# Feed-forward weight path: seven-product quad selection per block, DMA-accumulated low parts and product order

A Trainium2 kernel in Tile, reviewed for correctness before it was run.

## The reference

~~~python
import jax, jax.numpy as jnp
from jax import lax
import numpy as np
D_MODEL = 2048
BATCH = 1
SEQ = 256
DEPTH = 1
D_MIX = D_MODEL
D_LRU = D_MIX // 2
D_RET = D_MIX - D_LRU
LRU_BLOCKS = 8
LRU_BLOCK_W = D_LRU // LRU_BLOCKS
CONV_W = 4
LRU_C = 8.0
RET_HEADS = 8
RET_HD = D_RET // RET_HEADS
CHUNK = 128
ROPE_BASE = 10000.0
D_FF = ((8 * D_MODEL + 3 * 256 - 1) // (3 * 256)) * 256
EPS = 1e-6
SPLITS = (D_LRU, 2 * D_LRU, 2 * D_LRU + D_RET, 2 * D_LRU + 2 * D_RET, 2 * D_LRU + 3 * D_RET)
D_IN = 2 * D_LRU + 4 * D_RET
kernel_name = "hymba_rglru_retention_hybrid"
def rmsnorm(x, w):
    xf = x.astype(jnp.float32)
    y = xf * lax.rsqrt(jnp.mean(xf * xf, axis=-1, keepdims=True) + EPS)
    return (y * w.astype(jnp.float32)).astype(x.dtype)
def causal_depthwise_conv(x, w, b):
    S = x.shape[1]
    xp = jnp.pad(x, ((0, 0), (CONV_W - 1, 0), (0, 0)))
    y = b
    for tap in range(CONV_W):
        y = y + xp[:, tap:tap + S, :] * w[tap]
    return y
def rg_lru(u, wa, ba, wx, bx, lam):
    B, S, _ = u.shape
    uf = u.astype(jnp.float32)
    ub = uf.reshape(B, S, LRU_BLOCKS, LRU_BLOCK_W)
    r = jax.nn.sigmoid(jnp.einsum('bsnc,ncd->bsnd', ub, wa.astype(jnp.float32)).reshape(B, S, D_LRU) + ba)
    i = jax.nn.sigmoid(jnp.einsum('bsnc,ncd->bsnd', ub, wx.astype(jnp.float32)).reshape(B, S, D_LRU) + bx)
    log_a = LRU_C * r * jax.nn.log_sigmoid(lam.astype(jnp.float32))
    a = jnp.exp(log_a)
    b = jnp.sqrt(-jnp.expm1(2.0 * log_a)) * (i * uf)
    def combine(left, right):
        a1, b1 = left
        a2, b2 = right
        return a1 * a2, a2 * b1 + b2
    _, h = lax.associative_scan(combine, (a, b), axis=1)
    return h.astype(u.dtype)
def rope(t, cos, sin):
    half = t.shape[-1] // 2
    t1, t2 = t[..., :half], t[..., half:]
    c = cos[None, :, None, :]
    s = sin[None, :, None, :]
    return jnp.concatenate([t1 * c - t2 * s, t1 * s + t2 * c], axis=-1)
def retention(q, k, v, g, gn_w):
    B, S, _ = q.shape
    H, Dh, C = RET_HEADS, RET_HD, CHUNK
    N = S // C
    f32 = jnp.float32
    pos = jnp.arange(S, dtype=f32)
    inv_freq = ROPE_BASE ** (-jnp.arange(0, Dh, 2, dtype=f32) / Dh)
    ang = pos[:, None] * inv_freq[None, :]
    cos, sin = jnp.cos(ang), jnp.sin(ang)
    qh = rope(q.astype(f32).reshape(B, S, H, Dh), cos, sin)
    kh = rope(k.astype(f32).reshape(B, S, H, Dh), cos, sin) * (Dh ** -0.5)
    vh = v.astype(f32).reshape(B, S, H, Dh)
    qc = qh.reshape(B, N, C, H, Dh)
    kc = kh.reshape(B, N, C, H, Dh)
    vc = vh.reshape(B, N, C, H, Dh)
    log_gamma = jnp.log1p(-jnp.exp2(-5.0 - jnp.arange(H, dtype=f32)))
    idx = jnp.arange(C)
    diff = idx[:, None] - idx[None, :]
    causal = diff >= 0
    decay = jnp.where(causal[None], jnp.exp(log_gamma[:, None, None] * jnp.where(causal, diff, 0)[None].astype(f32)), 0.0)
    scores = jnp.einsum('bnqhd,bnkhd->bnhqk', qc, kc) * decay[None, None]
    inner = jnp.einsum('bnhqk,bnkhe->bnqhe', scores, vc)
    zeta = jnp.exp(log_gamma[None, :] * (C - 1 - idx).astype(f32)[:, None])
    kv = jnp.einsum('bnkhd,bnkhe->bnhde', kc * zeta[:, :, None], vc)
    chunk_decay = jnp.exp(log_gamma * C)[:, None, None]
    def step(R, kv_n):
        return R * chunk_decay + kv_n, R
    _, R_prev = lax.scan(step, jnp.zeros((B, H, Dh, Dh), f32), jnp.moveaxis(kv, 1, 0))
    R_prev = jnp.moveaxis(R_prev, 0, 1)
    xi = jnp.exp(log_gamma[None, :] * (idx + 1).astype(f32)[:, None])
    cross = jnp.einsum('bnqhd,bnhde->bnqhe', qc * xi[:, :, None], R_prev)
    o = (inner + cross).reshape(B, S, H, Dh)
    mu = jnp.mean(o, axis=-1, keepdims=True)
    var = jnp.mean(jnp.square(o - mu), axis=-1, keepdims=True)
    on = ((o - mu) * lax.rsqrt(var + EPS)).reshape(B, S, D_RET) * gn_w.astype(f32)
    return (jax.nn.silu(g.astype(f32)) * on).astype(q.dtype)
def setup_inputs(seed: int = 0) -> dict:
    key = jax.random.key(seed)
    ks = jax.random.split(key, 20)
    f32 = jnp.float32
    def nrm(k, shape, scale):
        return jax.random.normal(k, shape, f32) * scale
    u = jax.random.uniform(ks[8], (DEPTH, D_LRU), f32, 0.9, 0.999)
    s = u ** (1.0 / LRU_C)
    lru_lambda = jnp.log(s) - jnp.log1p(-s)
    return {
        "x": nrm(ks[0], (BATCH, SEQ, D_MODEL), 1.0),
        "ln1_w": 1.0 + nrm(ks[1], (DEPTH, D_MODEL), 0.02),
        "w_in": nrm(ks[2], (DEPTH, D_MODEL, D_IN), D_MODEL ** -0.5),
        "conv_w": nrm(ks[3], (DEPTH, CONV_W, D_LRU), CONV_W ** -0.5),
        "conv_b": nrm(ks[4], (DEPTH, D_LRU), 0.01),
        "gate_a_w": nrm(ks[5], (DEPTH, LRU_BLOCKS, LRU_BLOCK_W, LRU_BLOCK_W), LRU_BLOCK_W ** -0.5),
        "gate_a_b": nrm(ks[6], (DEPTH, D_LRU), 0.01),
        "gate_x_w": nrm(ks[7], (DEPTH, LRU_BLOCKS, LRU_BLOCK_W, LRU_BLOCK_W), LRU_BLOCK_W ** -0.5),
        "gate_x_b": nrm(ks[9], (DEPTH, D_LRU), 0.01),
        "lru_lambda": lru_lambda,
        "ret_gn_w": 1.0 + nrm(ks[10], (DEPTH, D_RET), 0.02),
        "w_out": nrm(ks[11], (DEPTH, D_MIX, D_MODEL), D_MIX ** -0.5),
        "ln2_w": 1.0 + nrm(ks[12], (DEPTH, D_MODEL), 0.02),
        "w_ffn_gate": nrm(ks[13], (DEPTH, D_MODEL, D_FF), D_MODEL ** -0.5),
        "w_ffn_up": nrm(ks[14], (DEPTH, D_MODEL, D_FF), D_MODEL ** -0.5),
        "w_ffn_down": nrm(ks[15], (DEPTH, D_FF, D_MODEL), D_FF ** -0.5),
        "final_norm_w": 1.0 + nrm(ks[16], (D_MODEL,), 0.02),
    }
def reference(x, ln1_w, w_in, conv_w, conv_b, gate_a_w, gate_a_b, gate_x_w, gate_x_b,
              lru_lambda, ret_gn_w, w_out, ln2_w, w_ffn_gate, w_ffn_up, w_ffn_down, final_norm_w):
    h = x
    for l in range(DEPTH):
        u = rmsnorm(h, ln1_w[l])
        proj = jnp.einsum('bsd,de->bse', u, w_in[l])
        lru_x, lru_g, q, k, v, ret_g = jnp.split(proj, SPLITS, axis=-1)
        lru_x = causal_depthwise_conv(lru_x, conv_w[l], conv_b[l])
        y_lru = rg_lru(lru_x, gate_a_w[l], gate_a_b[l], gate_x_w[l], gate_x_b[l], lru_lambda[l])
        y_lru = y_lru * jax.nn.gelu(lru_g)
        y_ret = retention(q, k, v, ret_g, ret_gn_w[l])
        y = jnp.concatenate([y_lru, y_ret], axis=-1)
        h = h + jnp.einsum('bse,ed->bsd', y, w_out[l])
        u = rmsnorm(h, ln2_w[l])
        ff = jax.nn.silu(jnp.einsum('bsd,df->bsf', u, w_ffn_gate[l])) * jnp.einsum('bsd,df->bsf', u, w_ffn_up[l])
        h = h + jnp.einsum('bsf,fd->bsd', ff, w_ffn_down[l])
    return rmsnorm(h, final_norm_w)
_drawn_inputs = setup_inputs
def setup_inputs(seed=0):
    import zlib
    import numpy as np
    out = dict(_drawn_inputs(seed))
    spreads = {}
    factors = {'ln1_w': 2.929,
     'conv_b': 9.048,
     'gate_a_b': 64.0,
     'gate_x_b': 64.0,
     'ret_gn_w': 6.952,
     'ln2_w': 4.275,
     'final_norm_w': 8.456}
    for name, (base, spread) in spreads.items():
        noise = np.random.default_rng([zlib.crc32(name.encode()), seed]).standard_normal(out[name].shape)
        drawn = base * np.exp(spread * noise) if base else spread * noise
        out[name] = __import__('jax').numpy.asarray(drawn.astype(out[name].dtype))
    for name, factor in factors.items():
        out[name] = (out[name] * factor).astype(out[name].dtype)
    return out
~~~

## The kernel before

This version passed the check below.

~~~python
import math
from contextlib import ExitStack
import concourse.bass as bass
import concourse.tile as tile
from concourse import mybir
from concourse._compat import with_exitstack
F32 = mybir.dt.float32
F32R = mybir.dt.float32r
AF = mybir.ActivationFunctionType
ALU = mybir.AluOpType
PSUM = bass.MemoryType.PSUM
P = 128
D = 2048
S = 256
KT = D // P
DFF = 5632
FT = DFF // P
NLRU = 8
NH = 8
EPS = 1e-6
TINY = 1e-30
C_LN1, C_LN2, C_CW, C_CB, C_BA, C_BX, C_LAM, C_GN = 0, 16, 32, 64, 72, 80, 88, 96
N_SMALL = 104
SUMMED = (1, 3, 5)
SUMMED_DOWN = (2, 6, 10, 14, 18)
@with_exitstack
def tile_hymba_layer(ctx: ExitStack, tc: tile.TileContext, A: dict, out: bass.AP):
    nc = tc.nc
    v, act, pool, pe = nc.vector, nc.scalar, nc.gpsimd, nc.tensor
    cpool = ctx.enter_context(tc.tile_pool(name="consts", bufs=1))
    apool = ctx.enter_context(tc.tile_pool(name="acts", bufs=58))
    xpool = ctx.enter_context(tc.tile_pool(name="resid", bufs=10))
    rpool = ctx.enter_context(tc.tile_pool(name="raw", bufs=5))
    wpool = ctx.enter_context(tc.tile_pool(name="split", bufs=4))
    early = ctx.enter_context(ExitStack())
    epool = early.enter_context(tc.tile_pool(name="conv", bufs=2))
    tpool = early.enter_context(tc.tile_pool(name="tmp", bufs=8))
    late = []
    pmm = ctx.enter_context(tc.tile_pool(name="pmm", bufs=4, space=PSUM))
    paux = ctx.enter_context(tc.tile_pool(name="paux", bufs=4, space=PSUM))
    counter = [0]
    def nm(s):
        counter[0] += 1
        return f"{s}_{counter[0]}"
    def act_tile(name, dt=F32):
        return apool.tile([P, 512], dt, tag="act", name=nm(name))
    def late_tile(name, dt=F32):
        return late[0].tile([P, 512], dt, tag="late", name=nm(name))
    def tmp(name):
        return tpool.tile([P, S], F32, tag="tmp", name=nm(name))
    def bank(name):
        return pmm.tile([P, 512], F32, tag="mm", name=nm(name))
    def aux(name):
        return paux.tile([P, 512], F32, tag="aux", name=nm(name))
    xt = []
    for i in range(KT // 2):
        xt.append(xpool.tile([P, 512], F32, tag="xh", name=f"x_{i}"))
    small = cpool.tile([P, N_SMALL], F32, name="small")
    def xs(k):
        return xt[k // 2][:, (k % 2) * S : (k % 2) * S + S]
    ident = cpool.tile([P, P], F32, name="ident")
    ones = cpool.tile([P, P], F32, name="ones")
    eps_t = cpool.tile([P, 1], F32, name="eps_t")
    v.memset(ones, 1.0)
    v.memset(eps_t, EPS)
    warm = cpool.tile([P, 1], F32, name="warm")
    act.activation(out=warm, in_=eps_t, func=AF.Tanh)
    ps_warm = aux("warm")
    for _ in range(9):
        pe.matmul(ps_warm[:, :P], ones, ones, start=True, stop=True)
    def col(c):
        return small[:, c : c + 1]
    def split(dst_h, dst_l, src):
        act.copy(out=dst_h, in_=src)
        v.tensor_tensor(out=dst_l, in0=src, in1=dst_h.bitcast(F32), op=ALU.subtract)
    class Unit:
        def __init__(self, src, pieces=1, before=None, after=None):
            self.src, self.pieces, self.before, self.after = src, pieces, before, after
            self.h, self.l = [], []
        def load(self, j):
            raw = rpool.tile([P, 1024], F32, tag="raw", name=nm("raw"))
            h = wpool.tile([P, 1024], F32R, tag="wh", name=nm("wh"))
            l = wpool.tile([P, 1024], F32R, tag="wl", name=nm("wl"))
            n = 1024 // self.pieces
            for p in range(self.pieces):
                o = p * n
                nc.sync.dma_start(out=raw[:, o : o + n], in_=self.src[:, j * 1024 + o : j * 1024 + o + n])
                if self.before:
                    self.before(j * self.pieces + p)
            for p in range(self.pieces):
                o = p * n
                split(h[:, o : o + n], l[:, o : o + n], raw[:, o : o + n])
                if self.after:
                    self.after(j * self.pieces + p)
            self.h.append(h)
            self.l.append(l)
        def part(self, k, w, c0, cw):
            o = k * w + c0
            j, o = o // 1024, o % 1024
            return self.h[j][:, o : o + cw], self.l[j][:, o : o + cw]
    halfway = []
    program = []
    def mm_fm(ps, wh, wl, hl, first, last):
        pe.matmul(ps, wh, hl, start=first, stop=False)
        pe.matmul(ps[:, :S], wl, hl[:, :S], start=False, stop=last)
    def mm_fm1(ps, wh, wl, hl, first, last):
        pe.matmul(ps, wh, hl[:, :S], start=first, stop=False)
        pe.matmul(ps, wh, hl[:, S:], start=False, stop=False)
        pe.matmul(ps, wl, hl[:, :S], start=False, stop=last)
    def mm_tm(ps, hl, t, wh, wl, first, last):
        if isinstance(hl, tuple):
            h, l, o = hl
            ah, al = h[:, o + t * P : o + t * P + P], l[:, o + t * P : o + t * P + P]
        else:
            ah, al = hl[:, t * P : t * P + P], hl[:, S + t * P : S + t * P + P]
        pe.matmul(ps, ah, wh, start=first, stop=False)
        pe.matmul(ps, ah, wl, start=False, stop=False)
        pe.matmul(ps, al, wh, start=False, stop=last)
    def halves(ps, dst):
        act.copy(out=dst, in_=ps[:, S : 2 * S])
        v.tensor_tensor(out=dst, in0=ps[:, :S], in1=dst, op=ALU.add)
    def fm_tile(unit, acts, order, post, one=False, room=bank):
        def run():
            ps = room("fm")
            for n, k in enumerate(order):
                if n == 8 and halfway:
                    halfway.pop()()
                wh, wl = unit.part(k, P, 0, P)
                if one:
                    mm_fm1(ps[:, :S], wh, wl, acts[k], n == 0, n == len(order) - 1)
                else:
                    mm_fm(ps, wh, wl, acts[k], n == 0, n == len(order) - 1)
            post(ps)
        program.append(([unit], run))
    def tm_block(units, acts, post, together=1, split=()):
        pieces = [(0, 0, 512)] + [(1, c0, cw) for c0, cw in split or [(0, 512)]]
        ps = {}
        def mm(unit, i, k, piece):
            t, c0, cw = piece
            wh, wl = unit.part(k, 512, c0, cw)
            first, last = i == 0 and k == 0, i == len(units) - 1 and k == 3
            mm_tm(ps[piece][:, c0 : c0 + cw], acts(4 * i + k), t, wh, wl, first, last)
        def chunk(first, group):
            def run():
                if first == 0:
                    for piece in pieces:
                        ps[piece] = bank("tm")
                its = [(unit, first + n, k) for n, unit in enumerate(group) for k in range(4)]
                if first + len(group) < len(units):
                    for it in its:
                        for piece in pieces:
                            mm(*it, piece)
                    return
                for piece in pieces:
                    for it in its:
                        mm(*it, piece)
                    t, c0, cw = piece
                    post(t, ps[piece], c0, cw)
            return run
        n = len(units) - together
        for i in range(n):
            program.append(([units[i]], chunk(i, [units[i]])))
        program.append((units[n:], chunk(n, units[n:])))
    later = []
    def defer(steps, f):
        later.append([steps, f])
    def tick():
        due = []
        for e in later:
            e[0] -= 1
        due = [e for e in later if e[0] <= 0]
        for e in due:
            later.remove(e)
        for e in due:
            e[1]()
    def rsqrt_small(dst, var, scale, n):
        t0 = cpool.tile([P, n], F32, name=nm("rs0"))
        t1 = cpool.tile([P, n], F32, name=nm("rs1"))
        act.activation(out=t1, in_=var, func=AF.Sqrt, scale=scale, bias=eps_t)
        v.tensor_scalar(out=t0, in0=var, scalar1=scale, scalar2=EPS, op0=ALU.mult, op1=ALU.add)
        v.reciprocal(out=t1, in_=t1)
        v.tensor_tensor(out=t0, in0=t0, in1=t1, op=ALU.mult)
        v.tensor_tensor(out=t0, in0=t0, in1=t1, op=ALU.mult)
        v.tensor_scalar(out=t0, in0=t0, scalar1=-0.5, scalar2=1.5, op0=ALU.mult, op1=ALU.add)
        v.tensor_tensor(out=dst, in0=t0, in1=t1, op=ALU.mult)
    def rms_scale(sumsq, r_tok, r_bc, then=None):
        ps = aux("rms")
        for t in range(2):
            pe.matmul(ps[:, 2 * t : 2 * t + 2], sumsq[:, t * P : t * P + P], ones[:, 0:2], start=True, stop=True)
        rsqrt_small(r_tok, ps[:, 0:4:2], 1.0 / D, 2)
        dg = tmp("diag")
        for t in range(2):
            v.tensor_scalar(
                out=dg[:, t * P : t * P + P], in0=ident, scalar1=r_tok[:, t : t + 1], scalar2=None, op0=ALU.mult
            )
        def spread():
            ps2 = aux("rmsb")
            pe.matmul(ps2[:, :S], ones, dg, start=True, stop=True)
            act.copy(out=r_bc, in_=ps2[:, :S])
            if then:
                then()
        halfway.append(spread)
    r1_tok = cpool.tile([P, 2], F32, name="r1_tok")
    r1 = cpool.tile([P, S], F32, name="r1")
    r2_tok = cpool.tile([P, 2], F32, name="r2_tok")
    sumsq = cpool.tile([P, 512], F32, name="sumsq")
    u = [None] * KT
    def make_u(k):
        hl = act_tile("u", F32R)
        act.activation(out=hl[:, :S], in_=xs(k), func=AF.Copy, scale=col(C_LN1 + k))
        v.scalar_tensor_tensor(
            out=hl[:, S:], in0=xs(k), scalar=col(C_LN1 + k), in1=hl[:, :S].bitcast(F32),
            op0=ALU.mult, op1=ALU.subtract,
        )
        u[k] = hl
    def squares():
        for i in range(KT // 2):
            sq = act_tile("sq") if i else sumsq
            act.activation(out=sq, in_=xt[i], func=AF.Square)
            if i:
                pool.tensor_tensor(out=sumsq, in0=sumsq, in1=sq, op=ALU.add)
        pool.tensor_tensor(out=sumsq[:, :S], in0=sumsq[:, :S], in1=sumsq[:, S:], op=ALU.add)
    gw = [None] * 4
    c2 = cpool.tile([P, NLRU], F32, name="c2")
    xcs = [None] * NLRU
    xc = [None] * 4
    tt = [None] * 4
    iu = [None] * 4
    hs = [None] * 4
    def pair(lst, n, name):
        if lst[n // 2] is None:
            lst[n // 2] = act_tile(name)
        return lst[n // 2][:, (n % 2) * S : (n % 2) * S + S]
    def load_gates():
        for i in range(4):
            raw = act_tile("gw")
            nc.sync.dma_start(out=raw, in_=A["gates"][i])
            gw[i] = (act_tile("gh", F32R), act_tile("gl", F32R))
            split(gw[i][0], gw[i][1], raw)
    def lru_decay():
        lam = small[:, C_LAM : C_LAM + NLRU]
        n8 = [P, NLRU]
        al, e, q, s, p = (cpool.tile(n8, F32, name=nm("lam")) for _ in range(5))
        v.scalar_tensor_tensor(out=al, in0=lam, scalar=-1.0, in1=lam, op0=ALU.mult, op1=ALU.max)
        act.activation(out=e, in_=al, func=AF.Tanh, scale=1.0 / 16.0)
        v.tensor_scalar(out=q, in0=e, scalar1=1.0, scalar2=None, op0=ALU.add)
        v.reciprocal(out=q, in_=q)
        v.scalar_tensor_tensor(out=e, in0=e, scalar=1.0, in1=q, op0=ALU.subtract, op1=ALU.mult)
        for _ in range(3):
            v.tensor_tensor(out=e, in0=e, in1=e, op=ALU.mult)
        v.tensor_scalar(out=q, in0=e, scalar1=2.0, scalar2=None, op0=ALU.add)
        v.reciprocal(out=q, in_=q)
        v.tensor_tensor(out=q, in0=q, in1=e, op=ALU.mult)
        v.tensor_tensor(out=s, in0=q, in1=q, op=ALU.mult)
        v.tensor_scalar(out=p, in0=s, scalar1=1.0 / 19.0, scalar2=None, op0=ALU.mult)
        for m in range(8, 0, -1):
            v.scalar_tensor_tensor(out=p, in0=p, scalar=1.0 / (2 * m + 1), in1=s, op0=ALU.add, op1=ALU.mult)
        v.scalar_tensor_tensor(out=p, in0=p, scalar=1.0, in1=q, op0=ALU.add, op1=ALU.mult)
        v.tensor_scalar(out=al, in0=lam, scalar1=-1.0, scalar2=0.0, op0=ALU.mult, op1=ALU.max)
        v.scalar_tensor_tensor(out=p, in0=p, scalar=2.0, in1=al, op0=ALU.mult, op1=ALU.add)
        v.tensor_scalar(out=c2, in0=p, scalar1=4.0, scalar2=None, op0=ALU.mult)
    def lru_in(n, ps):
        xe = epool.tile([P, 260], F32, tag="xe", name=nm("xe"))
        pool.memset(xe[:, 0:3], 0.0)
        v.tensor_tensor(out=xe[:, 3 : 3 + S], in0=ps[:, :S], in1=r1, op=ALU.mult)
        c = pair(xc, n, "xc")
        act.activation(out=c, in_=xe[:, 0:S], func=AF.Identity, scale=col(C_CW + n), bias=col(C_CB + n))
        for tap in range(1, 4):
            v.scalar_tensor_tensor(
                out=c, in0=xe[:, tap : tap + S], scalar=col(C_CW + 8 * tap + n), in1=c, op0=ALU.mult, op1=ALU.add
            )
        xcs[n] = act_tile("xcs", F32R)
        split(xcs[n][:, :S], xcs[n][:, S:], c)
    def lru_gate(n):
        c = pair(xc, n, "xc")
        ps = aux("gate")
        for g in range(2):
            wh, wl = (w[:, (n % 2) * 256 + g * P : (n % 2) * 256 + g * P + P] for w in gw[n // 2])
            mm_fm1(ps[:, g * S : g * S + S], wh, wl, xcs[n], True, True)
        r, i = tmp("r"), tmp("i")
        act.activation(out=r, in_=ps[:, :S], func=AF.Sigmoid, bias=col(C_BA + n))
        act.activation(out=i, in_=ps[:, S:], func=AF.Sigmoid, bias=col(C_BX + n))
        t = pair(tt, n, "tt")
        act.activation(out=t, in_=r, func=AF.Tanh, scale=c2[:, n : n + 1])
        v.tensor_scalar(out=t, in0=t, scalar1=TINY, scalar2=None, op0=ALU.max)
        pool.tensor_tensor(out=pair(iu, n, "iu"), in0=i, in1=c, op=ALU.mult)
    root = [None] * 4
    def lru_roots():
        for i in range(4):
            root[i] = act_tile("root")
            act.activation(out=root[i], in_=tt[i], func=AF.Sqrt)
    def lru_scan(n):
        t, s = pair(tt, n, "tt"), pair(root, n, "root")
        p, a, b = tmp("p"), tmp("a"), tmp("b")
        v.scalar_tensor_tensor(out=p, in0=t, scalar=1.0, in1=s, op0=ALU.add, op1=ALU.mult)
        v.reciprocal(out=p, in_=p)
        v.scalar_tensor_tensor(out=a, in0=t, scalar=1.0, in1=s, op0=ALU.subtract, op1=ALU.mult)
        v.scalar_tensor_tensor(out=a, in0=a, scalar=-1.0, in1=p, op0=ALU.mult, op1=ALU.mult)
        act.activation(out=b, in_=s, func=AF.Square)
        v.tensor_tensor(out=b, in0=b, in1=t, op=ALU.add)
        v.tensor_tensor(out=b, in0=b, in1=p, op=ALU.mult)
        v.tensor_tensor(out=b, in0=b, in1=pair(iu, n, "iu"), op=ALU.mult)
        v.tensor_tensor_scan(out=pair(hs, n, "hs"), data0=a, data1=b, initial=0.0, op0=ALU.mult, op1=ALU.add)
    y = [None] * KT
    def lru_out(n, ps):
        g, q = tmp("g"), tmp("q")
        v.tensor_tensor(out=g, in0=ps[:, :S], in1=r1, op=ALU.mult)
        act.activation(out=q, in_=g, func=AF.Square, scale=math.sqrt(0.044715))
        v.scalar_tensor_tensor(out=q, in0=q, scalar=1.0, in1=g, op0=ALU.add, op1=ALU.mult)
        act.activation(out=q, in_=q, func=AF.Tanh, scale=math.sqrt(2.0 / math.pi))
        v.scalar_tensor_tensor(out=g, in0=q, scalar=1.0, in1=g, op0=ALU.add, op1=ALU.mult)
        v.scalar_tensor_tensor(out=g, in0=g, scalar=0.5, in1=pair(hs, n, "hs"), op0=ALU.mult, op1=ALU.mult)
        hl = act_tile("y", F32R)
        split(hl[:, :S], hl[:, S:], g)
        y[n] = hl
    trig = [None]
    cr = cpool.tile([P, S], F32, name="cr")
    sr = cpool.tile([P, S], F32, name="sr")
    decay = [None] * NH
    qk = {}
    vv = [None] * 4
    sg = [None] * 4
    oo = [None] * 4
    def load_ret():
        for h in range(NH):
            decay[h] = act_tile("decay")
            pool.dma_start(out=decay[h][:, :384], in_=A["decay"][h])
    def rope_tables():
        pool.tensor_tensor(out=cr, in0=trig[0][:, :S], in1=r1, op=ALU.mult)
        pool.tensor_tensor(out=sr, in0=trig[0][:, S:], in1=r1, op=ALU.mult)
    half = {}
    def qk_half(which, j, e, ps):
        t = tmp("qk")
        halves(ps, t)
        half[(which, j, e)] = t
        if e == 1:
            a, b = half.pop((which, j, 0)), t
            o = act_tile("rope")
            m, n = tmp("m"), tmp("n")
            pool.tensor_tensor(out=m, in0=b, in1=sr, op=ALU.mult)
            pool.tensor_tensor(out=n, in0=a, in1=sr, op=ALU.mult)
            v.tensor_tensor(out=a, in0=a, in1=cr, op=ALU.mult)
            v.tensor_tensor(out=b, in0=b, in1=cr, op=ALU.mult)
            for g in range(2):
                rows, cs = slice(64 * g, 64 * g + 64), slice(S * g, S * g + S)
                v.tensor_tensor(out=o[0:64, cs], in0=a[rows, :], in1=m[rows, :], op=ALU.subtract)
                v.tensor_tensor(out=o[64:128, cs], in0=b[rows, :], in1=n[rows, :], op=ALU.add)
            qk[(which, j)] = o
    def v_out(c, t, ps):
        vv[2 * t + c] = act_tile("v")
        act.activation(out=vv[2 * t + c], in_=ps, func=AF.Copy, scale=r1_tok[:, t : t + 1])
    def rg_out(c, t, ps):
        g, s = act_tile("rg"), act_tile("sg")
        act.activation(out=g, in_=ps, func=AF.Copy, scale=r1_tok[:, t : t + 1])
        act.activation(out=s, in_=g, func=AF.Tanh, scale=0.5)
        v.scalar_tensor_tensor(out=s, in0=s, scalar=1.0, in1=g, op0=ALU.add, op1=ALU.mult)
        sg[2 * t + c] = s
    def head(h):
        cs = slice(S * (h % 2), S * (h % 2) + S)
        q, k = qk[("q", h // 2)][:, cs], qk[("k", h // 2)][:, cs]
        ps = aux("sc")
        pe.matmul(ps[:, 0:S], k[:, 0:P], q, start=True, stop=True)
        pe.matmul(ps[:, S : S + P], k[:, P:S], q[:, P:S], start=True, stop=True)
        sc = act_tile("sc")
        v.tensor_tensor(out=sc[:, :384], in0=ps[:, :384], in1=decay[h][:, :384], op=ALU.mult)
        def pv():
            c, o = h // 4, (h % 4) * P
            po = aux("pv")
            v0, v1 = vv[c][:, o : o + P], vv[2 + c][:, o : o + P]
            pe.matmul(po[:, 0:P], sc[:, 0:P], v0, start=True, stop=True)
            pe.matmul(po[:, P : 2 * P], sc[:, P : 2 * P], v0, start=True, stop=False)
            pe.matmul(po[:, P : 2 * P], sc[:, 2 * P : 3 * P], v1, start=False, stop=True)
            for t in range(2):
                if oo[2 * t + c] is None:
                    oo[2 * t + c] = act_tile("o")
                act.copy(out=oo[2 * t + c][:, o : o + P], in_=po[:, t * P : t * P + P])
                st = epool.tile([P, 6], F32, tag="st", name=nm("st"))
                v.bn_stats(out=st, in_=oo[2 * t + c][:, o : o + P])
                v.bn_aggr(out=mv[:, 8 * c + 4 * t + h % 4, :], in_=st)
        defer(1, pv)
    mv = cpool.tile([P, 16, 2], F32, name="mv")
    gr = cpool.tile([P, 16], F32, name="gr")
    gnh = cpool.tile([P, NH], F32, name="gnh")
    gm = cpool.tile([P, 16], F32, name="gm")
    def group_norm(c):
        ns = slice(8 * c, 8 * c + 8)
        rsqrt_small(gr[:, ns], mv[:, ns, 1], 1.0, 8)
        v.scalar_tensor_tensor(out=gm[:, ns], in0=mv[:, ns, 0], scalar=-1.0, in1=gr[:, ns], op0=ALU.mult, op1=ALU.mult)
        for t in range(2):
            o = oo[2 * t + c]
            for h in range(4):
                n = 8 * c + 4 * t + h
                oh = o[:, h * P : h * P + P]
                act.activation(out=oh, in_=oh, func=AF.Identity, scale=gr[:, n : n + 1], bias=gm[:, n : n + 1])
            v.tensor_tensor(out=o, in0=o, in1=sg[2 * t + c], op=ALU.mult)
        if c == 0:
            v.tensor_scalar(out=gnh, in0=small[:, C_GN : C_GN + NH], scalar1=0.5, scalar2=None, op0=ALU.mult)
    def ret_y(h):
        ps = aux("yt")
        for t in range(2):
            o = oo[2 * t + h // 4][:, (h % 4) * P : (h % 4) * P + P]
            pe.transpose(ps[:, t * P : t * P + P], o, ident)
        hl = act_tile("y", F32R)
        g = gnh[:, h : h + 1]
        act.activation(out=hl[:, :S], in_=ps[:, :S], func=AF.Copy, scale=g)
        v.scalar_tensor_tensor(
            out=hl[:, S:], in0=ps[:, :S], scalar=g, in1=hl[:, :S].bitcast(F32), op0=ALU.mult, op1=ALU.subtract
        )
        y[NLRU + h] = hl
    hh = [None] * (KT // 2)
    hf = [None]
    class Left:
        names = ("a11", "a21", "a12", "a22", "s1", "s2", "s3", "s4")
        def __init__(self, f, sums):
            self.h, self.l = [act_tile("ah", F32R)], [act_tile("al", F32R)]
            split(self.h[0], self.l[0], f)
            if sums:
                a11, a21, a12, a22 = (f[:, n * P : n * P + P] for n in range(4))
                g = act_tile("s")
                s1, s2, s3, s4 = (g[:, n * P : n * P + P] for n in range(4))
                v.tensor_tensor(out=s1, in0=a22, in1=a21, op=ALU.subtract)
                v.tensor_tensor(out=s2, in0=a11, in1=s1, op=ALU.add)
                v.tensor_tensor(out=s3, in0=a11, in1=a21, op=ALU.subtract)
                v.tensor_tensor(out=s4, in0=a12, in1=s2, op=ALU.subtract)
                self.h.append(act_tile("sh", F32R))
                self.l.append(act_tile("sl", F32R))
                split(self.h[1], self.l[1], g)
        def __getitem__(self, which):
            n = self.names.index(which)
            o = n % 4 * P
            return self.h[n // 4][:, o : o + P], self.l[n // 4][:, o : o + P]
    def out_post(f, ps):
        x = xs(f)
        if f < KT - 2:
            t = act_tile("op")[:, :S]
            halves(ps, t)
            v.tensor_tensor(out=x, in0=x, in1=t, op=ALU.add)
        else:
            v.tensor_tensor(out=x, in0=ps[:, :S], in1=x, op=ALU.add)
        if f % 2 == 0:
            hf[0] = act_tile("hf")
        act.activation(out=hf[0][:, (f % 2) * S : (f % 2) * S + S], in_=x, func=AF.Copy, scale=col(C_LN2 + f))
        if f % 2:
            hh[f // 2] = Left(hf[0], f // 2 in SUMMED)
        sq = sumsq[:, :S] if f == 0 else act_tile("sq")[:, :S]
        act.activation(out=sq, in_=x, func=AF.Square)
        if f:
            v.tensor_tensor(out=sumsq[:, :S], in0=sumsq[:, :S], in1=sq, op=ALU.add)
    r2_half = cpool.tile([P, 2], F32, name="r2_half")
    r2_sq = cpool.tile([P, 2], F32, name="r2_sq")
    def norm2():
        ps = bank("rms")
        for t in range(2):
            pe.matmul(ps[:, 2 * t : 2 * t + 2], sumsq[:, t * P : t * P + P], ones[:, 0:2], start=True, stop=True)
        rsqrt_small(r2_tok, ps[:, 0:4:2], 1.0 / D, 2)
        v.tensor_scalar(out=r2_half, in0=r2_tok, scalar1=0.5, scalar2=None, op0=ALU.mult)
        v.tensor_tensor(out=r2_sq, in0=r2_half, in1=r2_tok, op=ALU.mult)
    htok = {}
    def resid_tok(cb):
        for t in range(2):
            ps = bank("ht")
            for i in range(4):
                pe.transpose(ps[:, i * P : i * P + P], xs(4 * cb + i)[:, t * P : t * P + P], ident)
            htok[(cb, t)] = xpool.tile([P, 512], F32, tag="xh", name=nm("htok"))
            act.copy(out=htok[(cb, t)], in_=ps)
    NB = DFF // 512
    ff = [None] * (FT // 2)
    class Quad:
        def __init__(self, src, sums, before=None):
            self.src, self.sums, self.before = src, sums, before
            self.parts = {}
        def cut(self, names, raw):
            h, l = (wpool.tile([P, 1024], F32R, tag=g, name=nm(g)) for g in ("wh", "wl"))
            split(h, l, raw)
            for n, name in enumerate(names):
                self.parts[name] = h[:, n * 512 : n * 512 + 512], l[:, n * 512 : n * 512 + 512]
        def load(self, half):
            r = rpool.tile([P, 1024], F32, tag="raw", name=nm("raw"))
            nc.sync.dma_start(out=r, in_=self.src[:, half * 1024 : half * 1024 + 1024])
            if half == 0 and self.before:
                self.before()
            if not self.sums:
                self.cut(("b22", "b21") if half else ("b11", "b12"), r)
                return
            if half == 0:
                self.ra = r
                self.parts["b11"] = act_tile("bh", F32R), act_tile("bl", F32R)
                split(*self.parts["b11"], r[:, :512])
                return
            b11, b12, b22, b21 = self.ra[:, :512], self.ra[:, 512:], r[:, :512], r[:, 512:]
            ta, tb = (rpool.tile([P, 1024], F32, tag="raw", name=nm("sum")) for _ in range(2))
            t1, t2, t3, t4 = ta[:, :512], ta[:, 512:], tb[:, :512], tb[:, 512:]
            v.tensor_tensor(out=t1, in0=b11, in1=b12, op=ALU.add)
            v.tensor_tensor(out=t2, in0=t1, in1=b22, op=ALU.add)
            self.cut(("t1", "t2"), ta)
            v.tensor_tensor(out=t3, in0=b12, in1=b22, op=ALU.add)
            v.tensor_tensor(out=t4, in0=t2, in1=b21, op=ALU.add)
            self.cut(("t3", "t4"), tb)
            self.cut(("b22", "b21"), r)
    EIGHT = (
        ("c11", "a11", "b11"), ("c11", "a12", "b21"), ("c21", "a21", "b11"), ("c21", "a22", "b21"),
        ("c12", "a11", "b12"), ("c12", "a12", "b22"), ("c22", "a21", "b12"), ("c22", "a22", "b22"),
    )
    SEVEN = (
        ("p1", "a11", "b11"), ("p5", "s1", "t1"), ("p6", "s2", "t2"), ("p7", "s3", "t3"),
        ("c11", "a12", "b21"), ("c21", "a22", "t4"), ("c12", "s4", "b22"),
    )
    def block(quads, lefts, post, ps, tail=(), after=None):
        n = len(quads) - (2 if tail else 0)
        todo = [(i, c, a, b, 0, 512) for i, q in enumerate(quads[:n]) for c, a, b in (SEVEN if q.sums else EIGHT)]
        for c, c0, cw in tail:
            todo += [(n, c, a, b, c0, cw, i) for i in range(n, len(quads)) for o, a, b in EIGHT if o == c[:3]]
        firsts, lasts = {}, {}
        for m, (_, c, *_) in enumerate(todo):
            firsts.setdefault(c, m)
            lasts[c] = m
        at = [0]
        def step(i):
            def run():
                while at[0] < len(todo) and todo[at[0]][0] == i:
                    m, (_, c, a, b, c0, cw, *q) = at[0], todo[at[0]]
                    if firsts[c] == m:
                        ps[c] = (aux if c in ("c11", "c12", "c21", "c22") else bank)(c)
                    q = q[0] if q else i
                    (ah, al), (bh, bl) = lefts[q][a], (t[:, c0 : c0 + cw] for t in quads[q].parts[b])
                    p, last = ps[c][:, c0 : c0 + cw], lasts[c] == m
                    pe.matmul(p, ah, bh, start=firsts[c] == m, stop=False)
                    pe.matmul(p, ah, bl, start=False, stop=False)
                    pe.matmul(p, al, bh, start=False, stop=last)
                    if last:
                        post(c)
                    at[0] += 1
                if after:
                    after(i)
            return run
        for i in range(n):
            program.append(([quads[i]], step(i)))
        if tail:
            program.append((quads[n:], step(n)))
    def ffn_block(j):
        def after(i):
            if j == 0 and i == SUMMED[-1] + 1:
                norm2()
            if j in (1, 2) and i < 2:
                resid_tok(2 * j - 2 + i)
            if j == NB - 1 and i == 0:
                load_fw()
        ps = {}
        quads = [Quad(A["w_gu"][j * (KT // 2) + i], i in SUMMED) for i in range(KT // 2)]
        block(quads, hh, ffn_post(j, ps), ps, after=after)
    def ffn_post(j, ps):
        part = {}
        def other(c, name, a, b, op=ALU.subtract):
            part[c] = act_tile(name)
            v.tensor_tensor(out=part[c], in0=a, in1=b, op=op)
        def gated(t):
            g, u, th = part["c21" if t else "c11"], part["c22" if t else "c12"], act_tile("th")
            act.activation(out=th, in_=g, func=AF.Tanh, scale=r2_half[:, t : t + 1])
            v.scalar_tensor_tensor(out=g, in0=th, scalar=1.0, in1=g, op0=ALU.add, op1=ALU.mult)
            v.scalar_tensor_tensor(out=g, in0=u, scalar=r2_sq[:, t : t + 1], in1=g, op0=ALU.mult, op1=ALU.mult)
        def turn(b):
            pt = bank("ft")
            for c in range(2):
                for t, g in enumerate((part["c11"], part["c21"])):
                    o = c * S + t * P
                    pe.transpose(pt[:, o : o + P], g[:, (2 * b + c) * P : (2 * b + c) * P + P], ident)
            ff[2 * j + b] = act_tile("ff")
            act.copy(out=ff[2 * j + b], in_=pt)
        def post(c):
            if c == "p1":
                part["c11"] = act_tile("c11")
                act.copy(out=part["c11"], in_=ps[c])
            elif c == "p7":
                n = act_tile("n")
                v.tensor_tensor(out=n, in0=ps["p6"], in1=part["c11"], op=ALU.subtract)
                other("c12", "c12", n, ps["p5"])
                other("c21", "c21", n, ps["p7"])
                other("c22", "c22", part["c21"], ps["p5"])
            elif c in ("c11", "c12", "c22"):
                v.tensor_tensor(out=part[c], in0=ps[c], in1=part[c], op=ALU.add)
            elif c == "c21":
                v.tensor_tensor(out=part[c], in0=ps[c], in1=part[c], op=ALU.subtract)
            if c == "c12":
                gated(0)
            if c == "c22":
                gated(1)
                defer(2, lambda: turn(0))
                defer(2, lambda: turn(1))
        return post
    fw = [None] * 4
    def load_fw():
        for c in range(4):
            fw[c] = late_tile("fw")
            nc.sync.dma_start(out=fw[c], in_=A["final_norm_w"][c * 512 : c * 512 + 512].partition_broadcast(P))
    ssq = cpool.tile([P, 2, 5], F32, name="ssq")
    pre = cpool.tile([P, 2], F32, name="pre")
    m3 = cpool.tile([P, 2], F32, name="m3")
    r3 = cpool.tile([P, 2], F32, name="r3")
    dl = [None] * (FT // 2)
    def down_block(d):
        ps = {}
        def make(p):
            dl[p] = Left(ff[p], p in SUMMED_DOWN)
        def tile_of(c):
            return 2 * d + int(c[2]) - 1, int(c[1]) - 1
        def into(c, a, b=None, op=ALU.add):
            h = htok[tile_of(c)]
            t = a
            if b is not None:
                t = act_tile("part")
                v.tensor_tensor(out=t, in0=a, in1=b, op=ALU.subtract)
            v.tensor_tensor(out=h, in0=h, in1=t, op=op)
            return t
        def post(c):
            if c == "p1":
                ps["a1"] = act_tile("part")
                act.copy(out=ps["a1"], in_=ps[c])
                into("c11", ps["a1"])
            elif c == "p7":
                n = act_tile("n")
                v.tensor_tensor(out=n, in0=ps["p6"], in1=ps["a1"], op=ALU.subtract)
                into("c12", n, ps["p5"])
                m = into("c21", n, ps["p7"], ALU.subtract)
                into("c22", m, ps["p5"])
            elif c[0] == "c":
                cb, t = tile_of(c)
                if d and c == "c22":
                    h = htok[cb, t]
                    v.tensor_tensor(out=h[:, :S], in0=ps[c][:, :S], in1=h[:, :S], op=ALU.add)
                    down_post(cb, t, 0, S)
                    v.tensor_tensor(out=h[:, S:], in0=ps[c][:, S:], in1=h[:, S:], op=ALU.add)
                elif c == "c22b":
                    h = htok[cb, t][:, S:]
                    v.tensor_tensor(out=h, in0=ps[c][:, S:], in1=h, op=ALU.add)
                    down_post(cb, t, S, S)
                else:
                    h = htok[cb, t]
                    v.tensor_tensor(out=h, in0=ps[c], in1=h, op=ALU.add)
                    down_post(cb, t, 0, 512)
        n = FT // 2
        quads = [
            Quad(A["w_down"][d * n + i], i in SUMMED_DOWN, (lambda i=i: make(i)) if d == 0 else None) for i in range(n)
        ]
        tail = [("c11", 0, 512), ("c12", 0, 512), ("c21", 0, 512)]
        tail += [("c22", 0, S), ("c22b", S, S)] if d else [("c22", 0, 512)]
        block(quads, dl, post, ps, tail)
    def down_post(cb, t, c0, cw):
        h = htok[(cb, t)][:, c0 : c0 + cw]
        n = cb + (c0 > 0)
        j = act_tile("junk")
        act.activation(out=j[:, :cw], in_=h, func=AF.Square, accum_out=ssq[:, t, n : n + 1])
        if c0 + cw < 512 or cb < 3:
            pool.tensor_tensor(out=h, in0=h, in1=fw[cb][:, c0 : c0 + cw], op=ALU.mult)
            if (cb, t) == (2, 0):
                act.activation(out=warm, in_=ssq[:, t, n : n + 1], func=AF.Sqrt)
            if n == 2 + t:
                p = pre[:, t : t + 1]
                v.tensor_reduce(out=p, in_=ssq[:, t, : n + 1], axis=mybir.AxisListType.X, op=ALU.add)
                v.tensor_scalar(out=p, in0=p, scalar1=1.0 / D, scalar2=EPS, op0=ALU.mult, op1=ALU.add)
            return
        q, r, w = ssq[:, t, n : n + 1], r3[:, t : t + 1], m3[:, t : t + 1]
        act.activation(out=r, in_=q, func=AF.Sqrt, scale=1.0 / D, bias=pre[:, t : t + 1])
        v.tensor_scalar(out=w, in0=q, scalar1=1.0 / D, scalar2=pre[:, t : t + 1], op0=ALU.mult, op1=ALU.add)
        v.reciprocal(out=r, in_=r)
        v.tensor_scalar(out=w, in0=w, scalar1=-0.5, scalar2=r, op0=ALU.mult, op1=ALU.mult)
        v.tensor_scalar(out=w, in0=w, scalar1=r, scalar2=1.5, op0=ALU.mult, op1=ALU.add)
        v.tensor_scalar(out=r, in0=w, scalar1=r, scalar2=None, op0=ALU.mult)
        rows = out[t * P : t * P + P, :]
        for c in (0, 1, 3, 2):
            z = htok[(c, t)]
            if c == 3:
                v.scalar_tensor_tensor(
                    out=h, in0=h, scalar=r, in1=fw[cb][:, c0 : c0 + cw], op0=ALU.mult, op1=ALU.mult
                )
                if c0:
                    v.tensor_scalar(out=z[:, :c0], in0=z[:, :c0], scalar1=r, scalar2=None, op0=ALU.mult)
            elif c == 2 and t == 0:
                pool.tensor_scalar(out=z, in0=z, scalar1=r, scalar2=None, op0=ALU.mult)
            elif c == 1:
                act.activation(out=z, in_=z, func=AF.Copy, scale=r)
            else:
                v.tensor_scalar(out=z, in0=z, scalar1=r, scalar2=None, op0=ALU.mult)
            (act if c % 2 and t else nc.sync).dma_start(out=rows[:, c * 512 : c * 512 + 512], in_=z)
    def load_x(k):
        if k == 0:
            nc.sync.dma_start(out=small, in_=A["small"])
        if k < 2:
            nc.sync.dma_start(out=xt[0][:, k * S : k * S + S], in_=A["x"][0][:, k * S : k * S + S])
        elif k % 2 == 0:
            nc.sync.dma_start(out=xt[k // 2], in_=A["x"][k // 2])
    v0 = [
        Unit(A["w_v"][i], 2, lambda k, i=i: load_x(4 * i + k), lambda k, i=i: make_u(4 * i + k)) for i in range(4)
    ]
    def v0_out(t, ps, c0, cw):
        vv[2 * t] = act_tile("v")
        act.copy(out=vv[2 * t], in_=ps)
        if t == 0:
            return
        nc.sync.dma_start(out=ident, in_=A["ident"])
        squares()
        defer(2, load_gates)
        defer(3, lambda: halfway.append(lambda: rms_scale(sumsq[:, :S], r1_tok, r1, then)))
    def then():
        for t in range(2):
            pool.tensor_scalar(out=vv[2 * t], in0=vv[2 * t], scalar1=r1_tok[:, t : t + 1], scalar2=None, op0=ALU.mult)
        defer(2, lru_decay)
        trig[0] = act_tile("trig")
        nc.sync.dma_start(out=trig[0], in_=A["trig"])
    tm_block(v0, lambda k: u[k], v0_out)
    for n in range(NLRU):
        def post(ps, n=n):
            defer(max(1, 4 - n), lambda: lru_in(n, ps))
            defer(max(9, 12 - n), lambda: lru_gate(n))
            if n == NLRU - 1:
                defer(10, lru_roots)
                for m in range(NLRU):
                    defer((12, 15, 18, 20, 22, 24, 26, 28)[m], lambda m=m: lru_scan(m))
        fm_tile(Unit(A["w_lx"][n]), u, range(KT), post, one=True, room=aux if n in (2, 3, 6, 7) else bank)
    first = [True]
    for which in ("k", "q"):
        for j in range(4):
            for e in range(2):
                def post(ps, which=which, j=j, e=e):
                    if first[0]:
                        rope_tables()
                        first[0] = False
                    if (which, j, e) == ("q", 1, 0):
                        load_ret()
                    qk_half(which, j, e, ps)
                fm_tile(Unit(A["w_" + which][2 * j + e]), u, range(KT), post)
    tm_block([Unit(A["w_v"][4 + i]) for i in range(4)], lambda k: u[k], lambda t, ps, c0, cw: v_out(1, t, ps))
    for c in range(2):
        def post(t, ps, c0, cw, c=c):
            rg_out(c, t, ps)
            if t == 1:
                defer(2, lambda: group_norm(c))
                for h in range(4):
                    defer(4 + h // 2, lambda h=h: ret_y(4 * c + h))
        tm_block([Unit(A["w_rg"][4 * c + i]) for i in range(4)], lambda k: u[k], post)
    head_at = len(program) - 8
    for n in range(NLRU):
        fm_tile(Unit(A["w_lg"][n]), u, range(KT), lambda ps, n=n: lru_out(n, ps), one=True)
    order = list(range(6)) + list(range(NLRU, KT)) + [6, 7]
    for f in range(KT):
        fm_tile(Unit(A["w_out"][f]), y, order, lambda ps, f=f: out_post(f, ps), one=f >= KT - 2)
    def swap():
        early.close()
        late.append(ctx.enter_context(tc.tile_pool(name="late", bufs=5)))
    program.append(([], swap))
    for j in range(NB):
        ffn_block(j)
    for d in range(2):
        down_block(d)
    AHEAD = 3
    loads = [(un, j) for units, _ in program for un in units for j in range(2)]
    done, need = 0, 0
    for step, (units, run) in enumerate(program):
        need += 2 * len(units)
        while done < min(len(loads), need + AHEAD):
            un, j = loads[done]
            un.load(j)
            done += 1
        if head_at <= step < head_at + NH:
            head(step - head_at)
        run()
        tick()
    while later:
        tick()
def _fm(w, np):
    k, n = w.shape
    return w.reshape(k // P, P, n // P, P).transpose(2, 1, 0, 3).reshape(n // P, P, k)
def _tm(w, np):
    k, n = w.shape
    a = w.reshape(k // 512, 4, P, n // 512, 512).transpose(3, 0, 2, 1, 4)
    return a.reshape(n // 512 * (k // 512), P, 2048)
def _sides(w):
    k, n = w.shape
    a = w.reshape(k, n // 1024, 2, 512)
    return (a[:, :, e].reshape(k, n // 2) for e in range(2))
def _quads(left, right, np):
    k, n = left.shape
    a, b = (w.reshape(k // 256, 2, P, n // 512, 512).transpose(3, 0, 1, 2, 4) for w in (left, right))
    q = np.stack([a[:, :, 0], b[:, :, 0], b[:, :, 1], a[:, :, 1]], axis=3)
    return q.reshape(n // 512 * (k // 256), P, 2048)
def _rope_order(np):
    idx = []
    for j in range(NH // 2):
        for e in range(2):
            for h in (2 * j, 2 * j + 1):
                idx.extend(range(h * P + 64 * e, h * P + 64 * e + 64))
    return np.array(idx)
def kernel(**inputs):
    import numpy as np
    import concourse.bacc as bacc
    from concourse.bass_utils import run_bass_kernel_spmd
    f32 = np.float32
    g = {k: np.asarray(a) for k, a in inputs.items()}
    w_in = g["w_in"][0]
    seg = [w_in[:, i * 1024 : i * 1024 + 1024] for i in range(6)]
    rope = _rope_order(np)
    def cols(a):
        return a.reshape(-1, P).T
    arrays = {
        "x": g["x"][0].T.reshape(KT // 2, 2, P, S).transpose(0, 2, 1, 3).reshape(KT // 2, P, 512),
        "small": np.concatenate(
            [
                cols(g["ln1_w"][0]), cols(g["ln2_w"][0]), cols(g["conv_w"][0].reshape(-1)), cols(g["conv_b"][0]),
                cols(g["gate_a_b"][0]), cols(g["gate_x_b"][0]), cols(g["lru_lambda"][0]), cols(g["ret_gn_w"][0]),
            ],
            axis=1,
        ),
        "gates": np.stack([g["gate_a_w"][0], g["gate_x_w"][0]], axis=1)
        .reshape(4, 2, 2, P, P).transpose(0, 3, 1, 2, 4).reshape(4, P, 512),
        "w_lx": _fm(seg[0], np),
        "w_lg": _fm(seg[1], np),
        "w_q": _fm(seg[2][:, rope], np),
        "w_k": _fm(seg[3][:, rope], np),
        "w_v": _tm(seg[4], np),
        "w_rg": _tm(seg[5], np),
        "w_out": _fm(g["w_out"][0], np),
        "w_gu": _quads(g["w_ffn_gate"][0], g["w_ffn_up"][0], np),
        "w_down": _quads(*_sides(g["w_ffn_down"][0]), np),
        "final_norm_w": g["final_norm_w"],
    }
    pos = np.arange(S, dtype=f32)
    inv = (f32(10000.0) ** (-np.arange(0, P, 2, dtype=f32) / f32(P))).astype(f32)
    ang = (pos[:, None] * inv[None, :]).astype(f32)
    trig = np.concatenate([np.cos(ang).T, np.sin(ang).T], axis=1).astype(f32)
    arrays["trig"] = np.concatenate([trig, trig], axis=0)
    lg = np.log1p(-np.exp2(-5.0 - np.arange(NH, dtype=np.float64)))
    i, j = np.arange(S)[None, :], np.arange(P)[:, None]
    dec = np.where(i >= j, np.exp(lg[:, None, None] * np.maximum(i - j, 0)), 0.0) * P**-0.5
    arrays["decay"] = np.concatenate([dec, dec[:, :, :P]], axis=2).astype(f32)
    arrays["ident"] = np.eye(P, dtype=f32)
    nc = bacc.Bacc("TRN2", target_bir_lowering=False, num_devices=1)
    feed, aps = {}, {}
    for name, a in arrays.items():
        a = np.ascontiguousarray(a)
        feed[f"in_{name}"] = a
        aps[name] = nc.dram_tensor(f"in_{name}", a.shape, mybir.dt.from_np(a.dtype), kind="ExternalInput").ap()
    out = nc.dram_tensor("out", (S, D), F32, kind="ExternalOutput").ap()
    with tile.TileContext(nc, schedule_with_timeline_sim=True) as tc:
        tile_hymba_layer(tc, aps, out)
    r = run_bass_kernel_spmd(nc, [feed], core_ids=[0])
    return r.results[0]["out"].reshape(1, S, D)
~~~

## The change

The gate/up blocks use the seven-product scheme on more quads: four (1, 3, 4, 6) in the first seven blocks, and two (2, 4) in the later ones, where activation slots are scarcer. To pay for the extra vector sums, the low part of the `b22`/`b21` weights leaves the vector engine: ScalarE writes minus the high part and an accumulating DMA from the gpsimd queue adds the raw weight. The plain eight products are reordered so that those needing the second half of a quad come last, and that half is cut first in summed quads.

~~~diff
--- before.py
+++ after.py
@@ -20,9 +20,11 @@
 EPS = 1e-6
 TINY = 1e-30
 C_LN1, C_LN2, C_CW, C_CB, C_BA, C_BX, C_LAM, C_GN = 0, 16, 32, 64, 72, 80, 88, 96
 N_SMALL = 104
-SUMMED = (1, 3, 5)
+SUMMED = (1, 3, 4, 6)
+SUMMED_LATE = (2, 4)
+N_ADDED = 7
 SUMMED_DOWN = (2, 6, 10, 14, 18)
 @with_exitstack
 def tile_hymba_layer(ctx: ExitStack, tc: tile.TileContext, A: dict, out: bass.AP):
     nc = tc.nc
@@ -440,9 +442,9 @@
         if f % 2 == 0:
             hf[0] = act_tile("hf")
         act.activation(out=hf[0][:, (f % 2) * S : (f % 2) * S + S], in_=x, func=AF.Copy, scale=col(C_LN2 + f))
         if f % 2:
-            hh[f // 2] = Left(hf[0], f // 2 in SUMMED)
+            hh[f // 2] = Left(hf[0], f // 2 in SUMMED + SUMMED_LATE)
         sq = sumsq[:, :S] if f == 0 else act_tile("sq")[:, :S]
         act.activation(out=sq, in_=x, func=AF.Square)
         if f:
             v.tensor_tensor(out=sumsq[:, :S], in0=sumsq[:, :S], in1=sq, op=ALU.add)
@@ -465,11 +467,19 @@
             act.copy(out=htok[(cb, t)], in_=ps)
     NB = DFF // 512
     ff = [None] * (FT // 2)
     class Quad:
-        def __init__(self, src, sums, before=None):
-            self.src, self.sums, self.before = src, sums, before
+        def __init__(self, src, sums, before=None, added=False):
+            self.src, self.sums, self.before, self.added = src, sums, before, added
             self.parts = {}
+        def cut_added(self, names, raw):
+            h = wpool.tile([P, 1024], F32R, tag="wh", name=nm("wh"))
+            act.copy(out=h, in_=raw)
+            for n, name in enumerate(names):
+                hn, l = h[:, n * 512 : n * 512 + 512], act_tile("ln", F32R)
+                act.activation(out=l, in_=hn.bitcast(F32), func=AF.Copy, scale=-1.0)
+                pool.dma_start(out=l.bitcast(F32), in_=raw[:, n * 512 : n * 512 + 512], accum_op=ALU.add)
+                self.parts[name] = hn, l
         def cut(self, names, raw):
             h, l = (wpool.tile([P, 1024], F32R, tag=g, name=nm(g)) for g in ("wh", "wl"))
             split(h, l, raw)
             for n, name in enumerate(names):
@@ -479,9 +489,9 @@
             nc.sync.dma_start(out=r, in_=self.src[:, half * 1024 : half * 1024 + 1024])
             if half == 0 and self.before:
                 self.before()
             if not self.sums:
-                self.cut(("b22", "b21") if half else ("b11", "b12"), r)
+                (self.cut_added if half and self.added else self.cut)(("b22", "b21") if half else ("b11", "b12"), r)
                 return
             if half == 0:
                 self.ra = r
                 self.parts["b11"] = act_tile("bh", F32R), act_tile("bl", F32R)
@@ -491,16 +501,16 @@
             ta, tb = (rpool.tile([P, 1024], F32, tag="raw", name=nm("sum")) for _ in range(2))
             t1, t2, t3, t4 = ta[:, :512], ta[:, 512:], tb[:, :512], tb[:, 512:]
             v.tensor_tensor(out=t1, in0=b11, in1=b12, op=ALU.add)
             v.tensor_tensor(out=t2, in0=t1, in1=b22, op=ALU.add)
+            (self.cut_added if self.added else self.cut)(("b22", "b21"), r)
             self.cut(("t1", "t2"), ta)
             v.tensor_tensor(out=t3, in0=b12, in1=b22, op=ALU.add)
             v.tensor_tensor(out=t4, in0=t2, in1=b21, op=ALU.add)
             self.cut(("t3", "t4"), tb)
-            self.cut(("b22", "b21"), r)
     EIGHT = (
-        ("c11", "a11", "b11"), ("c11", "a12", "b21"), ("c21", "a21", "b11"), ("c21", "a22", "b21"),
-        ("c12", "a11", "b12"), ("c12", "a12", "b22"), ("c22", "a21", "b12"), ("c22", "a22", "b22"),
+        ("c11", "a11", "b11"), ("c21", "a21", "b11"), ("c12", "a11", "b12"), ("c22", "a21", "b12"),
+        ("c11", "a12", "b21"), ("c21", "a22", "b21"), ("c12", "a12", "b22"), ("c22", "a22", "b22"),
     )
     SEVEN = (
         ("p1", "a11", "b11"), ("p5", "s1", "t1"), ("p6", "s2", "t2"), ("p7", "s3", "t3"),
         ("c11", "a12", "b21"), ("c21", "a22", "t4"), ("c12", "s4", "b22"),
@@ -545,9 +555,11 @@
                 resid_tok(2 * j - 2 + i)
             if j == NB - 1 and i == 0:
                 load_fw()
         ps = {}
-        quads = [Quad(A["w_gu"][j * (KT // 2) + i], i in SUMMED) for i in range(KT // 2)]
+        added = j < N_ADDED
+        sums = SUMMED if added else SUMMED_LATE
+        quads = [Quad(A["w_gu"][j * (KT // 2) + i], i in sums, added=added) for i in range(KT // 2)]
         block(quads, hh, ffn_post(j, ps), ps, after=after)
     def ffn_post(j, ps):
         part = {}
         def other(c, name, a, b, op=ALU.subtract):
~~~

## The check

The check is the build for the chip, then a run in the instruction-level simulator with its race detector on. The run must end, and the outputs must be finite and agree with the reference within bounds. The ways it can end:

A. it passes
B. a data race: two accesses to the same memory (SBUF, PSUM or DRAM) that nothing orders, a PSUM bank conflict among them
C. a semaphore race: a wait that different increments can meet, or an increment or clear that is not ordered with a wait and can change what the wait sees
D. deadlock or hang: instructions wait on each other for ever, whether the build finds the cycle, the simulator stops, or the run times out
E. NaN or inf turns up in an output or on the way
F. wrong values: finite, but they differ from the reference by more than the check allows
G. a read of memory that was never written or still holds another tile's data, or an access out of bounds
H. the build refuses the kernel: no space, an operand or instruction that the hardware rules do not allow, or a check of the builder such as low-precision accumulation
I. the chip stops the program with an error

## The review, before the run

**Order of `norm2` against its readers: least trusted.**
- `ffn_block` keeps `if j == 0 and i == SUMMED[-1] + 1: norm2()`. With `SUMMED = (1, 3, 5)` this was i = 6. With `(1, 3, 4, 6)` it is i = 7, and `range(KT // 2)` ends at 7.
- `step(i)` runs every product of quad i with its `post(c)`, and only then `after(i)`. Quad 7 is plain, so the last products of `c11`, `c21`, `c12` and `c22` all lie in step 7.
- `post("c12")` calls `gated(0)` and `post("c22")` calls `gated(1)`. These read `r2_half[:, t : t + 1]` as the Tanh scale and `r2_sq[:, t : t + 1]` as the scalar.
- The only writers of `r2_half` and `r2_sq` are the last two lines of `norm2`, now traced after those reads.
- Dependencies follow trace order. The reads therefore get no producer, and the late writes become write-after-read behind them.
- Both tiles come from `cpool` (`bufs=1`, own names), so no earlier data is there. Block 0 reads never-written SBUF, which the simulator holds as NaN. Before the change, `norm2` ran after step 6 and step 7 read finished values.
- Reordering cannot repair this, because the late writes are held behind the reads. A builder that assigns slots at first write may object earlier.

**Accumulating DMA.** ACT writes `l = -h`, the DMA adds `raw`, and PE reads `l`. All three touch the same tile, so edges in the code's order order them. The queue is gpsimd, which the Trainium skill's "DMA: Bandwidth & Descriptors" requires for accumulation. Source and destination are both F32 through `bitcast`, so there is no cast. Each element is named once. Some doubt remains over whether the builder accepts an F32R operand last written through an F32 view. Numerically `raw - h` is the same residual as before.

**Activation slots (58).**
- Lefts 1, 2, 3, 4 and 6 carry sums: 5·4 + 3·2 = 26 tiles, against 22 before.
- End of the output projection: 16 `y` + 26 lefts + about 4 temporaries + 4 preloaded weight tiles = about 50.
- Block 6, step 6: at most 26 + 12 `ff` + 5 parts + 2 `bh`/`bl` + 4 `ln` = 49.
- Block 10, step 4: at most 26 + 20 + 5 + 2 = 53. Later steps hold fewer.
- The down blocks start while the old lefts are being freed, and their own counts are unchanged. No slot deadlock found.

**`wh`, `wl`, `raw`.** A summed quad needs three of the four `wh` slots. Adjacent quads 3 and 4 make quad 4's cuts wait for quad 3's products, which do not depend on quad 4. `raw` holds `ra`, `r`, `ta`, `tb` in five slots. Moving the `b22`/`b21` cut earlier creates no cycle.

**PSUM.** Quad 0 is plain in both sets and opens `c11`, `c21`, `c12`, `c22` in four aux banks. `p1`, `p5`, `p6`, `p7` take the four mm banks and are released at the last summed quad. Each product has its own bank, so one start flag cannot clear another group. `ht` transposes traced after step 1 may wait for the p banks, as they already did.

**Algebra.** Both sum sets lie inside `SUMMED + SUMMED_LATE`, so every `s1`..`s4` lookup exists. `p7` ends at quad 6 or 4, before the `c` posts at quad 7, so `part` is filled. In `EIGHT` the same eight products appear, only reordered. The down tail filters by output and keeps its `a11`, `a12` order.

The decisive fault is the unwritten `r2_half`/`r2_sq` in block 0. It may be reported as the read itself, as NaN downstream, or as a refusal or stall at build.

Chances: A 2%, B 1%, C 1%, D 8%, E 16%, F 2%, G 58%, H 11%, I 1%.

Forecast: G

## The result

The version read memory that it had not written, or went out of bounds.

~~~text
RuntimeError: Attempt to read data for sbuf tensor r2_half_119 (id: 30) accessed memory that's uninitialized
~~~

## The repair

A later version passed the same check. Against the failing version:

~~~diff
--- before.py
+++ after.py
@@ -549,7 +549,7 @@
             program.append((quads[n:], step(n)))
     def ffn_block(j):
         def after(i):
-            if j == 0 and i == SUMMED[-1] + 1:
+            if j == 0 and i == SUMMED[-1]:
                 norm2()
             if j in (1, 2) and i < 2:
                 resid_tok(2 * j - 2 + i)
~~~

## Why

**The fault.** The change replaced `SUMMED = (1, 3, 5)` with `SUMMED = (1, 3, 4, 6)` and left a line outside the diff unchanged: `if j == 0 and i == SUMMED[-1] + 1:`, which guards `norm2()`. The trigger therefore moved from i = 5 + 1 = 6 to i = 6 + 1 = 7.

A gate/up block has `KT // 2` = 8 quads, numbered 0 to 7, so i = 7 is the last step. In `step(i)` the `while` loop emits every product of quad i and calls `post(c)` wherever `if last:` holds. Only then does it call `after(i)`.

In block 0 (`added` is true, so `sums = SUMMED`) quad 7 is plain. It runs `EIGHT`, and the last products for `c11`, `c21`, `c12` and `c22` all fall in it. The code order in step 7 is then:

1. `post("c12")` calls `gated(0)`, which reads `r2_half[:, t : t + 1]` as the Tanh scale and then `r2_sq[:, t : t + 1]`.
2. `post("c22")` calls `gated(1)`, which reads the second column of each.
3. `after(7)` calls `norm2()`, the only writer of `r2_half` and `r2_sq`.

Dependencies are taken from the order in which the code emits accesses. The reads in block 0 have no earlier write to wait for, and the later write is instead held behind them. `r2_half` is a `cpool` tile of its own name in a `bufs=1` pool, so nothing filled it before. The simulator stopped at such a read: "sbuf tensor r2_half_119 (id: 30) accessed memory that's uninitialized". `gated` reads `r2_half` before `r2_sq`, which agrees with the tensor named.

**The repair.** One line: `if j == 0 and i == SUMMED[-1]:`. `norm2()` is now emitted after step 6, before any product of quad 7, so both `gated` calls follow the write and depend on it. This cures the order rather than quieting the check. It is also where the call effectively stood in the earlier passing version.

Step 6 is a sound place. `norm2` needs `sumsq`, which `out_post` finished before the feed-forward blocks, and an `mm` bank for `bank("rms")`. Quad 6 is the last summed quad, so `post("p7")` has emitted the last reads of the `p` banks by then.

**What has nothing to do with it.** The repair leaves `cut_added` and its accumulating DMA, the reordered `EIGHT`, the earlier `b22`/`b21` cut and `SUMMED_LATE` as they were, and that version passed. The one bad consequence that the check shows came from the new last element of `SUMMED`.

**Not settled.** The message names neither the instruction nor the engine. That the read is `gated(0)` follows from code order only. The repaired guard still depends on `SUMMED`: a tuple ending in 7 would move `norm2()` to the end of step 7 again, though by the code such a tuple would fail sooner, since `post("c22")` at the last plain quad would look up `part["c22"]` before `post("p7")` fills it (not run).

## On a chip

It would do harm on a chip: block 0 would scale its gate and up outputs by whatever those SBUF bytes held, and the write from `norm2` would land too late, so the first 512 feed-forward columns would most likely come out wrong with no error raised. This rests on the code's order of reads and write; no chip run is shown, and what the bytes would hold is not known.

## The review in hindsight

The review was right in both cause and letter. The deciding step was to follow an unchanged line that reads a changed constant: "With `(1, 3, 4, 6)` it is i = 7, and `range(KT // 2)` ends at 7", joined to the observation that "`step(i)` runs every product of quad i with its `post(c)`, and only then `after(i)`".

It then closed the obvious escape, that the scheduler might sort things out, by noting that the late writes become write-after-read behind the reads. It named `r2_half` and `r2_sq` as the unwritten tiles, and the tool named `r2_half`.

It left open whether the build would object first, or whether NaN would be reported downstream. The run shows that the build accepted the kernel and that the read itself was reported. Its clearances of the accumulating DMA, the slot counts and the PSUM banks are consistent with the repaired version, which kept all of those lines and passed. No real flaw stands out.

## What to carry to other kernels

When a change edits a constant tuple or count, search for every use of it, above all derived indices such as `X[-1] + 1` on lines outside the diff, and recompute each with the new numbers. Where a value is produced by a hook that runs at the end of a loop step, check that no consumer is emitted in that same step or earlier. Automatic dependency tracking follows the order in which the code emits accesses, so a producer emitted after its reader is ordered after it and cannot rescue it.
